# A change to a kernel

A Trainium2 kernel in raw Bass. Each change is traced through the code before it is run; then its result is given, and at the end why.

## The inputs

From the reference program:

~~~python
D_MODEL = 1024
BATCH = 1
SEQ = 256
DEPTH = 2
CHUNK = 64
Q_BLOCK = 128
EPS = 1e-6
N_A_LAYERS = DEPTH // 2
N_B_LAYERS = DEPTH - N_A_LAYERS
A_HEADS = 6
A_HEAD_DIM = 128
A_WIDTH = A_HEADS * A_HEAD_DIM
CONV_K = 4
B_HEADS = 6
QK_NOPE = 128
QK_ROPE = 64
V_HEAD = 128
Q_LORA = 256
KV_LORA = 256
B_WIDTH = B_HEADS * V_HEAD
ROPE_THETA = 10000.0
N_MEM = 256
MEM_HEADS = 4
MEM_HEAD_DIM = 64
MEM_WIDTH = MEM_HEADS * MEM_HEAD_DIM
D_FF = 2816
MIX_WIDTH = A_WIDTH + MEM_WIDTH
A_IN = 4 * A_WIDTH + 2 * A_HEADS + MEM_WIDTH
B_IN = Q_LORA + MEM_WIDTH
DEPTH_2 = 1
D_MIX = D_MODEL
W_POOL = D_MIX // 4
W_SCONV = D_MIX // 4
W_CONF = D_MIX // 4
W_ATTN = D_MIX // 4
POOL_WINDOWS = (2, 4, 8, 16)
N_POOL_GROUPS = len(POOL_WINDOWS)
POOL_GROUP = W_POOL // N_POOL_GROUPS
SCONV_K = 3
CONF_K = 31
N_HEADS = 4
HEAD_V = W_ATTN // N_HEADS
HEAD_QK = HEAD_V // 2
SPLIT_SIZES = (W_POOL, W_SCONV, W_SCONV, W_SCONV, W_CONF, W_CONF, W_ATTN, W_ATTN, W_ATTN)
D_IN = sum(SPLIT_SIZES)
def setup_inputs(seed=0):
    out = dict(first_inputs(seed))
    for name, value in second_inputs(seed + 1).items():
        if name != "x":
            out[name + "_2"] = value
    return out
def setup_inputs(seed=0):
    import zlib
    import numpy as np
    out = dict(_drawn_inputs(seed))
    spreads = {}
    factors = {'ffn1_norm': 3.597,
     'ffn2_norm': 4.316,
     'mem_norm': 8.0,
     'a_out_norm': 4.748,
     'b_q_norm': 8.0,
     'kv_in_norm': 8.0,
     'kv_lat_norm': 8.0,
     'conf_dw_b_2': 5.305,
     'conf_ln_g_2': 3.932,
     'conf_ln_b_2': 8.0,
     'q_norm_g_2': 4.413,
     'k_norm_g_2': 4.621,
     'lam_q2_2': 2.791,
     'lam_k2_2': 8.0,
     'subln_g_2': 3.512,
     'pool_scale_2': 2.743,
     'norm2_g_2': 3.075}
    for name, (base, spread) in spreads.items():
        noise = np.random.default_rng([zlib.crc32(name.encode()), seed]).standard_normal(out[name].shape)
        drawn = base * np.exp(spread * noise) if base else spread * noise
        out[name] = __import__('jax').numpy.asarray(drawn.astype(out[name].dtype))
    for name, factor in factors.items():
        out[name] = (out[name] * factor).astype(out[name].dtype)
    return out
~~~

## The kernel

This version passes the check below. Parts that the changes do not touch are left out, as marked.

~~~python
import concourse.bass as bass
from concourse import mybir
from contextlib import ExitStack
P = 128
SEQ = 256
TB = SEQ // P
D = 1024
KB = D // P
FF = 2816
CW = 256
STEPS = FF // CW
TILE = KB * CW
# ... lines 13 to 16 left out
HALF = 64
AH = 6
BH = 6
MH = 4
LEVELS = 6
# ... lines 22 to 48 left out
    at, where = 0, {}
# ... lines 50 to 54 left out
VERSIONS = ["ffn0", "ain", "mem", "out0", "ffn1", "ffn2", "bin", "out1", "ffn3", "in2", "out2", "ffn4"]
# ... lines 56 to 117 left out
    for part in IN2_ORDER:
# ... lines 119 to 124 left out
def program(nc, d, out):
# ... lines 126 to 133 left out
    version = {name: v for v, name in enumerate(VERSIONS)}
# ... lines 135 to 139 left out
    before = dict(zip(VERSIONS[1:], VERSIONS))
# ... lines 141 to 149 left out
    with ExitStack() as ctx:
        enter = ctx.enter_context
        def sb(name, shape, dt=f32):
            return enter(nc.sbuf_tensor(name, shape, dt))
        S = {n: enter(nc.semaphore(n)) for n in SEMS}
# ... lines 155 to 158 left out
        X = sb("x_res", [P, TB, D])
        T8 = sb("t8", [P, KB, SEQ])
# ... lines 161 to 174 left out
        SMALL = sb("small", [P, 256])
# ... lines 176 to 183 left out
        PS = enter(nc.psum_tensor("ps", [P, 8, 512], f32))
# ... lines 185 to 187 left out
        def con(name, a=0, n=None):
            lo, hi = CC[name]
            return CON[:, lo + a:(hi if n is None else lo + a + n)]
# ... lines 191 to 201 left out
        def bank(b, w=512):
            return PS[:, b, 0:w]
# ... lines 204 to 223 left out
        HW = TB * AH * HALF
        MT = G1[:, 0:HW].rearrange("p (a b) -> p a b", b=HALF)
        V0, ST = (area(Y0 + U + i * HW, AH, P) for i in range(2))
        AT = Y0 + 3 * U
# ... lines 228 to 231 left out
        LT = area(AT + 5 * HW, TB * AH, P)
        KSQ = area(AT + 5 * HW, AH, SEQ)
        XM, XT, P1 = (area(AT + (7 + i) * HW, TB * AH, HALF) for i in range(3))
# ... lines 235 to 334 left out
        def _(sp):
            for tb in range(TB):
                sp.dma_start(X[:, tb, 0:512], d["x"][tb * P:(tb + 1) * P, 0:512]).then_inc(S["x_loaded"], 16)
            sp.dma_start(RAW[:, 0, 0:TILE // 2], d["tiles"][0, :, 0:TILE // 2]).then_inc(S["w_first"], 16)
            sp.dma_start(RAW[:, 0, TILE // 2:], d["tiles"][0, :, TILE // 2:]).then_inc(w_loaded[0], 16)
            for tb in range(TB):
                sp.dma_start(X[:, tb, 512:], d["x"][tb * P:(tb + 1) * P, 512:]).then_inc(S["x_right"], 16)
# ... lines 342 to 345 left out
                sp.dma_start(RAW[:, n % RING, 0:w], d["tiles"][n, :, 0:w]).then_inc(w_loaded[n % RING], 16)
# ... lines 347 to 353 left out
        def _(act):
# ... lines 355 to 379 left out
            def norm(name):
                squares(X, MSV, x_ready(name))
                deviation(name)
            def operand_hi(name):
                act.wait_ge(S["tile_used"], last_use(name, 1))
                for p in range(4):
                    act.wait_ge(S["t8_ready"], 4 * t8_no[name] + p + 1)
                    nc.scalar.activation(XH[:, 2 * p:2 * p + 2, :], T8[:, 2 * p:2 * p + 2, :],
                                         ACT.Copy).then_inc(S["hi_ready"], 1)
            def turned_hi(name, u):
                half, tb = divmod(u, 2)
                if version[name]:
                    act.wait_ge(S["tile_used"], last_use(name, half))
                act.wait_ge(S["xt_ps"], 4 * turn_no[name] + u + 1)
                for k in range(4):
                    kb = 4 * half + k
# ... lines 396 to 402 stand in the diff
                        if tb == 0:
                            act.wait_ge(S["gu_ps"], STEPS * f + s + 1)
                        else:
                            act.wait_ge(S["tile_used"], n0 + 2 if s == 0 else n0 + 3 * s + 1)
                        if s == 0 and tb == 0 and name in SCALES:
                            act.wait_ge(S["norm_rs"], scale_no[name] + 1)
                        nc.scalar.activation(SG[:, tb, :], bank(gu_bank(s, tb), CW), ACT.Silu,
                                             scale=RSV[:, tb:tb + 1]).then_inc(S["sg_ready"], 1)
                def hidden_hi(s):
                    act.wait_ge(S["ht_ps"], STEPS * f + s + 1)
                    nc.scalar.activation(HH[:, 2 * (s % 2):2 * (s % 2) + 2, :], pairs(bank(6)), ACT.Copy).then_inc(S["h_hi"], 1)
                if name != "ffn0":
                    for u in range(4):
                        turned_hi(name, u)
                w_hi(n0 + 2)
                if first:
                    first()
# ... lines 420 to 426 stand in the diff
                    w_hi(n0 + 3 * s + 3)
                    if mid:
                        mid(s)
                    if s < STEPS - 1:
                        w_hi(n0 + 3 * s + 4)
                    hidden_hi(s)
                    if early:
                        early(s)
                w_hi(n0 + 3 * STEPS + 1)
# ... lines 436 to 438 left out
            nc.scalar.activation(TINY, con("ident", 0, 2), ACT.Copy)
# ... lines 440 to 451 left out
            def x_squares():
# ... lines 453 to 457 left out
                squares(X, MSV)
# ... lines 459 to 519 left out
            def values_out(r):
                act.wait_ge(S["vt_ps"], r + 1)
                for k in range(4):
                    tb, h = divmod(4 * r + k, AH)
# ... lines 524 to 526 left out
            def keys_out(r):
                act.wait_ge(S["vt_ps"], 5 - r)
                act.wait_ge(S["lvl_m"], 2 * LEVELS)
# ... lines 530 to 532 left out
                last.then_inc(S["vb_sb"], 1)
            def level_p1(s):
# ... lines 535 to 541 stand in the diff
            def mem_out(t):
                act.wait_ge(S["tile_used"], m0 + t + 1)
                dst = (MEM_K, MEM_V)[t % 2][t // 2]
                nc.scalar.activation(dst[:, :, :], pairs(bank(MEM_BANK[t])), ACT.Copy).then_inc(S["mem_evac"], 1)
            def m0_exp(u):
# ... lines 547 to 549 left out
                else:
                    act.wait_ge(S["act_ready"], 4 * version["mem"] + 4)
# ... lines 552 to 579 left out
            def heads_hi(k):
                tb, part = divmod(k, 2)
# ... lines 582 to 613 left out
            nc.scalar.activation(ED, PS[:, 7, 12:18], ACT.Exp).then_inc(S["gcol_sb"], 1)
# ... lines 615 to 633 left out
            nc.scalar.activation(SDK, PS[:, 7, 32:44], ACT.Sqrt, bias=EPS).then_inc(S["l2_sd"], 1)
# ... lines 635 to 641 left out
            nc.scalar.activation(LTS[0:HALF, :, :], LT[0:HALF, :, 0:HALF], ACT.Copy)
            nc.scalar.activation(LTS[HALF:P, :, :], LT[HALF:P, :, HALF:P], ACT.Copy).then_inc(S["lts_ready"], 1)
# ... lines 644 to 672 left out
            keys_out(1)
            act.wait_ge(S["ss_ps"], 2)
# ... lines 675 to 685 stand in the diff
                nc.scalar.activation(V0[:, 3 * hg:3 * hg + 3, :], heads(4 + hg), ACT.Copy).then_inc(S["vals_sb"], 1)
            m0_turned(1)
# ... lines 688 to 721 left out
                    nc.scalar.activation(SIN, ANG_S, ACT.Sin).then_inc(S["rope_tab"], 1)
                    nc.scalar.activation(COS, ANG_C, ACT.Sin).then_inc(S["rope_tab"], 1)
# ... lines 724 to 737 stand in the diff
                last = nc.scalar.activation(CK[:, tb, 2 * P + ROPE:], bank(7)[:, 2 * P:2 * P + ROPE], ACT.Copy, scale=r)
                link(last)
                nc.scalar.activation(CK[:, tb, 0:2 * P], bank(7, 2 * P), ACT.Copy, scale=r).then_inc(S["kv_sb"], 1)
            def kv_deviation():
# ... lines 742 to 768 stand in the diff
                elif s == 5:
# ... lines 770 to 788 stand in the diff
            n0 = tile0["bin"]
            norm("bin")
            act.wait_ge(S["tile_used"], n0 + 1)
            nc.scalar.activation(QM[:, :, :], PS[:, 5:7, 0:SEQ], ACT.Copy).then_inc(S["qm_ready"], 1)
# ... lines 793 to 946 left out
            def out2_hi(p):
                dst = HH[:, 2 * p:2 * p + 2, :] if p < 2 else XH[:, 4:6, :]
                j = 2 * OUT2_ORDER[p]
                nc.scalar.activation(dst, T8[:, j:j + 2, :], ACT.Copy).then_inc(S["hi_ready"], 1)
# ... lines 951 to 974 left out
            nc.scalar.activation(T8[:, 2:4, :], pairs(bank(3)), ACT.Copy).then_inc(S["mix_act"], 1)
# ... lines 976 to 1003 left out
        def _(dve):
# ... lines 1005 to 1009 left out
            def w_lo(n):
# ... lines 1011 to 1014 left out
                nc.vector.tensor_tensor(WL[:, n % RING, 0:w], RAW[:, n % RING, 0:w], WH[:, n % RING, 0:w],
                                        ALU.subtract).then_inc(S["w_split"], 1)
            def operand_lo_all(name):
                for p in range(4):
                    dve.wait_ge(S["hi_ready"], 4 * version[name] + p + 1)
                    nc.vector.tensor_tensor(XL[:, 2 * p:2 * p + 2, :], T8[:, 2 * p:2 * p + 2, :],
                                            XH[:, 2 * p:2 * p + 2, :], ALU.subtract).then_inc(S["act_ready"], 1)
            def turned_lo(name, u):
                half, tb = divmod(u, 2)
                dve.wait_ge(S["hi_ready"], 4 * version[name] + u + 1)
# ... lines 1025 to 1028 left out
                last.then_inc(S["act_ready"], 1)
# ... lines 1030 to 1042 left out
            def ffn(f, name, start, first=None, early=None):
                n0 = tile0[name]
                def hidden(s):
                    for tb in range(TB):
                        dve.wait_ge(S["sg_ready"], TB * (STEPS * f + s) + tb + 1)
                        nc.vector.scalar_tensor_tensor(out=HF[:, tb, :], in0=bank(gu_bank(s, tb))[:, CW:2 * CW],
                                                       scalar=RSV[:, tb:tb + 1], in1=SG[:, tb, :], op0=ALU.mult,
                                                       op1=ALU.mult).then_inc(S["h_raw"], 1)
                def hidden_lo(s):
                    dve.wait_ge(S["h_hi"], STEPS * f + s + 1)
                    half = slice(2 * (s % 2), 2 * (s % 2) + 2)
                    nc.vector.tensor_tensor(HL[:, half, :], pairs(bank(6)), HH[:, half, :], ALU.subtract).then_inc(S["h_ready"], 1)
                start()
                w_lo(n0 + 2)
                if first:
                    first()
                w_lo(n0 + 3)
                hidden(0)
                w_lo(n0 + 4)
                hidden_lo(0)
                for s in range(1, STEPS):
                    w_lo(n0 + 3 * s + 2)
                    hidden(s)
                    w_lo(n0 + 3 * s + 3)
                    if s < STEPS - 1:
                        w_lo(n0 + 3 * s + 4)
                    hidden_lo(s)
                    if early:
                        early(s)
# ... lines 1072 to 1123 left out
            ffn(0, "ffn0", ffn0_start, lambda: inverse("ffn0"), mem_normed)
# ... lines 1125 to 1135 left out
            def stacked(b, r=slice(0, P)):
                return PS[r, b, 0:AH * HALF].rearrange("p (a b) -> p a b", b=HALF)
# ... lines 1138 to 1149 left out
            def level_part(s, g):
                r = slice(AH * g, AH * g + AH)
# ... lines 1152 to 1170 stand in the diff
                for k in range(4):
                    m = 4 * r + k
# ... lines 1173 to 1175 left out
            def m0_maxima(u):
                c = slice(2 * u, 2 * u + 2)
                dve.wait_ge(S["att_s"], u + 1)
                link(nc.vector.tensor_reduce(M0MX[:, c], pairs(bank(2 + u % 2)), axis=AX.X, op=ALU.max))
                nc.vector.tensor_scalar(M0NM[:, c], M0MX[:, c], -MEM_SCALE, None, ALU.mult).then_inc(S["att_nm"], 1)
            def out_sums(tb):
                for hg in range(2):
                    h = slice(6 * tb + 3 * hg, 6 * tb + 3 * hg + 3)
                    dve.wait_ge(S["o_sq"], 2 * tb + hg + 1)
                    last = nc.vector.tensor_reduce(OMS[:, h], OSQ[:, tb, 3 * hg * P:(3 * hg + 3) * P].rearrange("p (a b) -> p a b", b=P),
                                                   axis=AX.X, op=ALU.add)
# ... lines 1187 to 1202 left out
            def heads_lo(k):
                tb, part = divmod(k, 2)
# ... lines 1205 to 1241 left out
            for r in range(3):
                dve.wait_ge(S["rows_ps"], r + 4)
                dve.wait_ge(S["e_sb"], r + 1)
                for k in range(4):
                    m = 4 * r + k
                    last = nc.vector.scalar_tensor_tensor(out=LT[:, m, :], in0=bank(4 + r)[:, k * P:(k + 1) * P], scalar=RK[:, m:m + 1],
# ... lines 1248 to 1250 left out
            for r in range(3):
                dve.wait_ge(S["rows_ps"], r + 7)
                dve.wait_ge(S["mats_ready"], r + 4)
                v = LT[:, 4 * r:4 * r + 4, :]
# ... lines 1255 to 1259 left out
            for g in range(2):
                r = slice(AH * g, AH * g + AH)
                dve.wait_ge(S["lvl_m"], g + 1)
                nc.vector.tensor_tensor(XT[:, r, :], over(con("ident64"), AH), MT[:, r, :], ALU.subtract).then_inc(S["lvl_xt"], 1)
            for g in range(2):
                r = slice(AH * g, AH * g + AH)
                dve.wait_ge(S["lvl_p1"], g + 1)
                nc.vector.tensor_tensor(XM[:, r, :], over(con("ident64"), AH), stacked(4 + g), ALU.subtract).then_inc(S["lvl_x"], 1)
            next_part(1)
            w_lo(n0 + 14)
            conv(3)
# ... lines 1271 to 1289 stand in the diff
            level_inverse(5)
            m0_maxima(2)
            dve.wait_ge(S["lvl_p1"], 14)
            for g in range(2):
                dve.wait_ge(S["lvl_zt"], 2 * (LEVELS - 1) + g + 1)
                nc.vector.tensor_scalar(LT[0:HALF, AH * g:AH * g + AH, HALF:P], stacked(6 + g, slice(0, HALF)), -1.0, None,
# ... lines 1296 to 1328 left out
            dve.wait_ge(S["hi_ready"], 4 * version["out0"] + 1)
            nc.vector.tensor_tensor(HL[:, 0:2, :], pairs(bank(0)), HH[:, 0:2, :], ALU.subtract).then_inc(S["act_ready"], 1)
            w_lo(n0 + 19)
            dve.wait_ge(S["hi_ready"], 4 * version["out0"] + 2)
            heads_lo(0)
            heads_lo(1).then_inc(S["act_ready"], 1)
            dve.wait_ge(S["hi_ready"], 4 * version["out0"] + 3)
            heads_lo(2).then_inc(S["act_ready"], 1)
            dve.wait_ge(S["hi_ready"], 4 * version["out0"] + 4)
            heads_lo(3).then_inc(S["act_ready"], 1)
# ... lines 1339 to 1341 left out
            def angles():
                dve.wait_ge(S["pos_loaded"], 16)
                link(nc.vector.tensor_copy(ANG, POSI))
                link(nc.vector.tensor_scalar(ANG, ANG, con("inv_freq"), None, ALU.mult))
                link(nc.vector.tensor_scalar(TURN, ANG, 1.0 / (2 * PI), ROUND, ALU.mult, ALU.add))
                link(nc.vector.tensor_scalar(TURN, TURN, -ROUND, None, ALU.add))
                for part in TWO_PI:
                    link(nc.vector.scalar_tensor_tensor(out=ANG, in0=TURN, scalar=-part, in1=ANG, op0=ALU.mult, op1=ALU.add))
# ... lines 1350 to 1354 left out
            ffn(1, "ffn1", lambda: after_pairs("out0", "ffn1"), lambda: inverse("ffn1"), lambda s: angles() if s == 1 else None)
            def kv_early(s):
# ... lines 1357 to 1360 left out
                        last = nc.vector.tensor_scalar(CK[:, tb, 0:2 * P], CK[:, tb, 0:2 * P], KRC[:, tb:tb + 1], None, ALU.mult)
                    last.then_inc(S["lat_f"], 1)
# ... lines 1363 to 1369 stand in the diff
                    nc.vector.tensor_tensor(KRZ[HALF:P, 1, :], KR[HALF:P, :], ROT[HALF:P, 0, :], ALU.add).then_inc(S["rope_done"], 1)
            ffn(2, "ffn2", lambda: after_ffn("ffn1", "ffn2"), lambda: inverse("ffn2"), kv_early)
            after_ffn("ffn2", "bin")
# ... lines 1373 to 1386 left out
            def m1_maxima(u):
                c = slice(2 * u, 2 * u + 2)
                dve.wait_ge(S["att_s"], MH + u + 1)
                link(nc.vector.tensor_reduce(M0MX[:, c], pairs(bank(5 - 2 * (u % 2))), axis=AX.X, op=ALU.max))
# ... lines 1391 to 1396 left out
            def ml_maxima(u):
                b = bank(5 - u % 2)
                dve.wait_ge(S["att_s"], 2 * MH + u + 1)
                link(nc.vector.memset(b[0:HALF, :].rearrange("p (a b) -> p a b", b=SEQ)[:, :, HALF:P], NEG))
                mx = ml(0, u, 3)
                link(nc.vector.tensor_reduce(mx, b[:, 0:3 * P].rearrange("p (a b) -> p a b", b=P), axis=AX.X, op=ALU.max))
# ... lines 1403 to 1411 left out
            def ml_lo(u):
                if u % 2:
                    dve.wait_ge(S["hi_ready"], 4 * version["out1"] + 2 + u // 2)
                else:
                    dve.wait_ge(S["att_hi"], u // 2 + 1)
                nc.vector.tensor_tensor(XL[:, u, :], bank(7, SEQ), XH[:, u, :], ALU.subtract).then_inc(S["act_ready" if u % 2 else "att_lo"], 1)
# ... lines 1418 to 1452 left out
            dve.wait_ge(S["hi_ready"], 4 * version["out1"] + 1)
            nc.vector.tensor_tensor(XL[:, 6:8, :], pairs(bank(7)), XH[:, 6:8, :], ALU.subtract).then_inc(S["act_ready"], 1)
# ... lines 1455 to 1479 left out
            def mixer_early(s):
                if s == 1:
# ... lines 1482 to 1486 left out
                    nc.vector.tensor_reduce(LAMS, LAMP[:, :, :], axis=AX.X, op=ALU.add).then_inc(S["lam_prod"], 1)
# ... lines 1488 to 1497 left out
            for tb in range(TB):
                nc.vector.tensor_tensor(T8T[:, tb, :], X[:, tb, :], G1[:, :], ALU.mult).then_inc(S["y_ready"], 1)
# ... lines 1500 to 1508 left out
            for tb in range(TB):
                nc.vector.tensor_scalar(X[:, tb, :], T8T[:, tb, :], MS1[:, tb:tb + 1], None, ALU.mult).then_inc(S["x_scaled"], 1)
# ... lines 1511 to 1565 left out
            for tb in range(TB):
                dve.wait_ge(S["qk_sq"], tb + 1)
                nc.vector.tensor_reduce(QSS[:, 16 * tb:16 * tb + 16], QSQ[:, tb, :].rearrange("p (a b) -> p a b", b=32),
                                        axis=AX.X, op=ALU.add).then_inc(S["qk_red"], 1)
# ... lines 1570 to 1583 left out
            def out2_lo(p):
                dve.wait_ge(S["hi_ready"], 4 * version["out2"] + p + 1)
# ... lines 1586 to 1588 left out
                nc.vector.tensor_tensor(lo[:, k, :], T8[:, j:j + 2, :], hi[:, k, :], ALU.subtract).then_inc(S["act_ready"], 1)
# ... lines 1590 to 1619 left out
            nc.vector.tensor_tensor(T8[:, 2:4, :], T8[:, 2:4, :], SC_, ALU.mult).then_inc(S["sconv_ready"], 1)
# ... lines 1621 to 1641 left out
            dve.wait_ge(S["hi_ready"], 4 * version["out2"] + 4)
            nc.vector.scalar_tensor_tensor(out=XL[:, 6:8, :], in0=pairs(bank(6)), scalar=SUBG[:, 0:1], in1=XH[:, 6:8, :],
                                           op0=ALU.mult, op1=ALU.subtract).then_inc(S["act_ready"], 1)
# ... lines 1645 to 1649 left out
        def _(pe):
            def f32mm(o, w, a, start=True, stop=True):
                return nc.tensor.matmul(o, w, a, start=start, stop=stop, skip_group_check=True)
# ... lines 1653 to 1660 left out
                    last = nc.tensor.transpose(bank(2 * tb + half)[:, k * P:(k + 1) * P], X[:, tb, kb * P:(kb + 1) * P], con("ident"))
# ... lines 1662 to 1672 left out
            def operand(name, kb):
                if name in TURNED and kb % 4 == 0:
                    pe.wait_ge(S["act_ready"], 4 * version[name] + kb // 2 + 2)
                elif name is not None and kb % 2 == 0:
                    pe.wait_ge(S["act_ready"], 4 * version[name] + kb // 2 + 1)
# ... lines 1678 to 1688 left out
            def opening_by_feature(name, n, outs):
                v = 4 * version[name]
                tile_ready(n)
                for g in range(2):
# ... lines 1693 to 1701 left out
                    pe.wait_ge(S["act_ready"], v + 2 * g + 2)
# ... lines 1703 to 1727 left out
            def ffn(f, name, after=None, extra=None, more=None):
                n0 = tile0[name]
                def gate_up(s, g):
                    n = (n0 if s == 0 else n0 + 3 * s - 1) + g
                    tile_ready(n)
                    for tb in range(TB):
                        if s >= 2 and g == 0:
                            pe.wait_ge(S["h_raw"], TB * (STEPS * f + s - 1) + tb + 1)
                        if s == 0:
                            pe.wait_ge(S["act_ready"], 4 * version[name] + 2 * g + tb + 1)
# ... lines 1738 to 1742 left out
                def opening(g):
# ... lines 1744 to 1757 left out
                    for tb in range(TB):
                        pe.wait_ge(S["act_ready"], v + tb)
# ... lines 1760 to 1766 left out
                def starting(g):
# ... lines 1768 to 1784 left out
                    for tb in range(TB):
                        pe.wait_ge(S["act_ready"], 2 * g + tb + 1)
# ... lines 1787 to 1850 left out
            def out_pairs(name, t, us, first, closing=None):
# ... lines 1852 to 1854 left out
                for u in us:
# ... lines 1856 to 1859 left out
                    if name == "out0":
                        pe.wait_ge(S["act_ready"], 4 * version[name] + (1 if t == 0 else 2 if tb == 0 else 4 if p == 2 else 3))
                    else:
                        pe.wait_ge(S["act_ready"], 4 * version[name] + t + 1)
# ... lines 1864 to 1888 left out
            def queries_decays(g):
                n = n0 + g
                tile_ready(n)
                for tb in range(TB):
                    t = slice(tb * P, (tb + 1) * P)
                    pe.wait_ge(S["hi_ready"], 4 * version["ain"] + 2 * g + tb + 1)
# ... lines 1895 to 1900 left out
                for tb in range(TB):
                    t = slice(tb * P, (tb + 1) * P)
                    pe.wait_ge(S["act_ready"], 4 * version["ain"] + 2 * g + tb + 1)
# ... lines 1904 to 1950 left out
            def col(b, k, w=P):
                return bank(b)[:, k * w:(k + 1) * w]
            def decay_sums():
# ... lines 1954 to 1957 left out
                f32mm(PS[:, 7, 2 * AH:3 * AH], con("after"), GG[:, 0:AH]).then_inc(S["gcol_ps"], 1)
# ... lines 1959 to 1988 left out
            def turn_values(r):
# ... lines 1990 to 1992 left out
                elif r == 1:
# ... lines 1994 to 1996 left out
                for k in range(4):
                    tb, h = divmod(4 * r + k, AH)
                    last = nc.tensor.transpose(col(VT_BANK[r], k), Yv[:, h, tb * P:(tb + 1) * P], con("ident"))
                last.then_inc(S["vt_ps"], 1)
            def turn_keys(r):
                pe.wait_ge(S["qd_ready"], 3 - r)
                for h in range(4 * r, min(4 * r + 4, AH)):
# ... lines 2004 to 2008 left out
                    last = nc.tensor.transpose(col(r, h - 4 * r), Yk[:, h, 0:P], con("ident"))
                last.then_inc(S["vt_ps"], 1)
            def query_products(r):
# ... lines 2012 to 2014 left out
                elif r == 1:
# ... lines 2016 to 2019 left out
                for k in range(4):
                    tb, h = divmod(4 * r + k, AH)
                    t = slice(tb * P, (tb + 1) * P)
                    if r == 2:
                        length(QSQ0, 1, SEQ, 2 * k)
                        length(QSQ0, 1, SEQ, 2 * k + 1)
# ... lines 2026 to 2067 stand in the diff
                elif u == 1:
                    pe.wait_ge(S["gate_sb"], 2)
# ... lines 2070 to 2075 left out
            def m0_turn(u):
# ... lines 2077 to 2082 left out
                for kb in range(TB):
                    for q in range(TB):
                        last = nc.tensor.transpose(bank(1)[:, kb * SEQ + q * P:kb * SEQ + (q + 1) * P],
                                                   M0S[u % 2][:, q, kb * P:(kb + 1) * P], con("ident"))
# ... lines 2087 to 2098 left out
            def first_values(hg):
                if hg == 0:
                    pe.wait_ge(S["xtf_diag"], 1)
                    pe.wait_ge(S["xtf_low"], 1)
                    pe.wait_ge(S["lvl_p1sb"], 12)
# ... lines 2104 to 2137 left out
            def turn_heads(tb):
                if tb == 0:
                    pe.wait_ge(S["os_sb"], 2)
                for part in range(2):
                    pe.wait_ge(S["og_ready"], 2 * tb + part + 1)
                    for h in range(4 * part, 4 + 2 * part):
                        last = nc.tensor.transpose(col((6 if tb == 0 else 4) + part, h % 4), OG[:, tb, h * P:(h + 1) * P], con("ident"))
# ... lines 2145 to 2152 left out
            for b in range(2):
                for tb in range(TB):
                    last = nc.tensor.transpose(bank(7)[:, b * SEQ + tb * P:b * SEQ + (tb + 1) * P], QMT[:, tb, b * P:(b + 1) * P], con("ident"))
# ... lines 2156 to 2185 left out
            turn_group(4)
            group(5, 0, 1)
# ... lines 2188 to 2214 stand in the diff
            m0_scores(3)
            m0_values(0)
# ... lines 2217 to 2239 left out
            for b in range(2):
                for tb in range(TB):
                    last = nc.tensor.transpose(bank(0)[:, b * SEQ + tb * P:b * SEQ + (tb + 1) * P], OM[:, tb, b * P:(b + 1) * P], con("ident"))
# ... lines 2243 to 2246 left out
            turn_heads(1)
            for t in range(3):
# ... lines 2249 to 2262 stand in the diff
                for kb in range(KB):
                    last = f32mm(bank(7, 2 * P + ROPE), T8[:, kb, tb * P:(tb + 1) * P], KVD[:, kb, :], kb == 0, kb == KB - 1)
                last.then_inc(S["kv_ps"], 1)
            def kv_turn_rope():
                pe.wait_ge(S["kv_sb"], 6)
                for tb in range(TB):
                    last = nc.tensor.transpose(bank(7)[:, tb * P:(tb + 1) * P], CK[:, tb, 2 * P:], con("ident"))
                last.then_inc(S["kv_ps"], 1)
            def kv_swap():
                pe.wait_ge(S["kv_sb"], 7)
                f32mm(bank(7, SEQ), con("swap"), KR).then_inc(S["kv_ps"], 1)
            def kv_turn_latent():
                pe.wait_ge(S["lat_f"], 1)
                pe.wait_ge(S["rope_done"], 1)
                for b in range(2):
                    for tb in range(TB):
                        last = nc.tensor.transpose(bank(7)[:, b * SEQ + tb * P:b * SEQ + (tb + 1) * P], CK[:, tb, b * P:(b + 1) * P], con("ident"))
                last.then_inc(S["kv_ps"], 1)
            def kv_keys(j):
                pe.wait_ge(S["kv_sb"], 8 + j)
# ... lines 2283 to 2286 left out
                last.then_inc(S["kv_ps"], 1)
            def kv_values(j):
                pe.wait_ge(S["kv_sb"], 11 + j)
# ... lines 2290 to 2292 left out
                else:
                    for tb in range(TB):
                        for kb in range(2):
                            last = f32mm(bank(7)[:, tb * SEQ:(tb + 1) * SEQ], LAT[:, kb, tb * P:(tb + 1) * P],
# ... lines 2297 to 2304 stand in the diff
                    kv_turn_rope()
                elif s == 5:
# ... lines 2307 to 2318 stand in the diff
                elif s in (5, 6):
                    kv_keys(2 * s - 10)
                elif s == 7:
                    kv_values(1)
            ffn(2, "ffn2", "bin", kv_extra, kv_more)
# ... lines 2324 to 2333 left out
            def latent_lengths():
                pe.wait_ge(S["lat_sq"], 1)
                for tb in range(TB):
                    for b in range(2):
                        last = f32mm(PS[:, 4, tb:tb + 1], LSQ[:, b, tb * P:(tb + 1) * P], con("ones", 0, 1), b == 0, b == 1)
# ... lines 2339 to 2353 left out
            def swap(j):
                pe.wait_ge(S["uq_evac"], (2, 4, 6)[j])
                f32mm(bank((1, 4, 1)[j])[:, SEQ:], con("swap"), QR[:, j, :]).then_inc(S["uq_ps"], 1)
# ... lines 2357 to 2394 left out
                    last = nc.tensor.transpose(bank(6)[:, i * P:(i + 1) * P], MLE[u % 3][:, i * P:(i + 1) * P], con("ident"))
                last.then_inc(S["att_t"], 1)
            def ml_values(u):
# ... lines 2398 to 2400 left out
                else:
                    pe.wait_ge(S["act_ready"], 4 * version["out1"] + 1 + u // 2)
# ... lines 2403 to 2440 left out
                    last = nc.tensor.transpose(bank(7)[:, b * SEQ + tb * P:b * SEQ + (tb + 1) * P], OM1[:, tb, b * P:(b + 1) * P], con("ident"))
# ... lines 2442 to 2490 left out
                    last = nc.tensor.transpose(bank(6)[:, i * P:(i + 1) * P], DF_S[u % 2][:, 0, i * P:(i + 1) * P], con("ident"))
# ... lines 2492 to 2555 left out
                        last = nc.tensor.transpose(bank(6)[:, b * SEQ + tb * P:b * SEQ + (tb + 1) * P], CN[:, tb, b * P:(b + 1) * P], con("ident"))
# ... lines 2557 to 2559 left out
            def out2(p, units):
                n = tile0["out2"] + p
                if 0 in units:
                    tile_ready(n)
                    pe.wait_ge(S["act_ready"], 4 * version["out2"] + p + 1)
# ... lines 2565 to 2600 left out
            for b in range(2):
                for tb in range(TB):
                    last = nc.tensor.transpose(bank(6)[:, b * SEQ + tb * P:b * SEQ + (tb + 1) * P], OT[:, tb, b * P:(b + 1) * P], con("ident"))
            last.then_inc(S["mix_ps"], 1)
            out2(3, range(4))
            ffn(4, "ffn4", "end")
        @block.gpsimd
        def _(pool):
# ... lines 2609 to 2611 left out
                ins.then_inc(S["pool_step"], 1)
                pool.wait_ge(S["pool_step"], step[0])
# ... lines 2614 to 2620 stand in the diff
            pool.dma_start(bass.AP(bias_rows, 0, [[ROW + 1, P], [2 * SEQ, MH], [1, 2 * SEQ]]), BROW).then_inc(S["bias_dma"], 16)
            pool.wait_ge(S["bias_dma"], 16)
# ... lines 2623 to 2701 left out
~~~

## The check

Each version is built for the chip and then run in the instruction-level simulator with its race detector on. The run must end, and the outputs must be finite and agree with the reference within bounds. A version can fail by a data race, a semaphore race, a deadlock, NaN or inf, wrong values, a read of memory that it has not written, or a refusal by the build. The simulator fills memory that was never written with NaN and refuses most reads of bytes that still belong to an earlier tile.

## Change 1, to the kernel above

~~~diff
--- before.py
+++ after.py
@@ -396,7 +396,7 @@
                     last = nc.scalar.activation(XH[:, kb, tb * P:(tb + 1) * P], bank(2 * tb + half)[:, k * P:(k + 1) * P],
                                                 ACT.Copy, scale=gain(name, kb))
                 last.then_inc(S["hi_ready"], 1)
-            def ffn(f, name, first=None, early=None, mid=None):
+            def ffn(f, name, first=None, early=None, mid=None, still=None):
                 n0 = tile0[name]
                 def gate(s):
                     for tb in range(TB):
@@ -420,7 +420,11 @@
                 w_hi(n0 + 3)
                 gate(0)
                 w_hi(n0 + 4)
+                if still:
+                    still(0)
                 hidden_hi(0)
+                if still:
+                    still(1)
                 for s in range(1, STEPS):
                     w_hi(n0 + 3 * s + 2)
                     gate(s)
@@ -535,7 +539,7 @@
                 for g in range(2):
                     act.wait_ge(S["lvl_p1"], 2 * s + g + 1)
                     if s > 1:
-                        act.wait_ge(S["lvl_zt"], 2 * (s - 2) + g + 1)
+                        act.wait_ge(S["lvl_z"], 2 * (s - 1))
                     r = slice(HALF, P) if s == LEVELS else slice(0, P)
                     nc.scalar.activation(P1[r, 6 * g:6 * g + 6, :], PS[r, 4 + g, 0:6 * HALF].rearrange("p (a b) -> p a b", b=HALF),
                                          ACT.Copy).then_inc(S["lvl_p1sb"], 1)
@@ -675,11 +679,12 @@
             nc.scalar.activation(SDQ, PS[:, 1, SEQ:SEQ + 12], ACT.Copy).then_inc(S["l2_sd"], 1)
             keys_out(0)
             level_p1(6)
+            act.wait_ge(S["lvl_zt"], 2 * LEVELS - 2)
+            for r in (slice(0, HALF), slice(HALF, P)):
+                last = nc.scalar.activation(LT[r, :, r].rearrange("p (g k) c -> p g k c", g=2),
+                                            PS[r, 6:8, 0:AH * HALF].rearrange("p g (k c) -> p g k c", c=HALF), ACT.Copy)
+            last.then_inc(S["xtf_diag"], 1)
             m0_turned(0)
-            act.wait_ge(S["lvl_xt"], 12)
-            act.wait_ge(S["lvl_p1"], 14)
-            nc.scalar.activation(LT[0:HALF, :, 0:HALF], XT[0:HALF, :, :], ACT.Copy)
-            nc.scalar.activation(LT[HALF:P, :, HALF:P], XT[HALF:P, :, :], ACT.Copy).then_inc(S["xtf_diag"], 1)
             m0_exp(2)
             for hg in range(2):
                 act.wait_ge(S["vals_ps"], hg + 1)
@@ -724,14 +729,14 @@
             ffn(1, "ffn1", lambda: norm("ffn1"), sines)
             def kv_turned(u):
                 half, tb = divmod(u, 2)
-                act.wait_ge(S["kv_ps"], u + 1)
+                act.wait_ge(S["act_ready"], 4 * version["ffn2"] + u + 1)
                 for k in range(4):
                     kb = 4 * half + k
-                    last = nc.scalar.activation(T8[:, kb, tb * P:(tb + 1) * P], bank(7)[:, k * P:(k + 1) * P], ACT.Copy,
+                    last = nc.scalar.activation(T8[:, kb, tb * P:(tb + 1) * P], bank(2 * tb + half)[:, k * P:(k + 1) * P], ACT.Copy,
                                                 scale=par("kv_in_norm", kb, 1))
                 last.then_inc(S["kv_sb"], 1)
             def kv_down(tb):
-                act.wait_ge(S["kv_ps"], 5 + tb)
+                act.wait_ge(S["kv_ps"], 1 + tb)
                 r = RSV[:, tb:tb + 1]
                 nc.scalar.activation(CK[:, tb, 0:2 * P], bank(7, 2 * P), ACT.Square, scale=r, accum_out=KSS[:, tb:tb + 1])
                 nc.scalar.activation(CK[:, tb, 2 * P:2 * P + ROPE], bank(7)[:, 2 * P:2 * P + ROPE], ACT.Copy, scale=r)
@@ -742,27 +747,28 @@
                 act.wait_ge(S["kv_sb"], 6)
                 nc.scalar.activation(KSS, KSS, ACT.Sqrt, bias=EPS, scale=1.0 / (2 * P)).then_inc(S["lat_sd"], 1)
             def kv_rope():
-                act.wait_ge(S["kv_ps"], 7)
+                act.wait_ge(S["kv_ps"], 3)
                 nc.scalar.activation(KR, bank(7, SEQ), ACT.Copy).then_inc(S["kv_sb"], 1)
             def kv_latent():
-                act.wait_ge(S["kv_ps"], 9)
+                act.wait_ge(S["kv_ps"], 5)
                 for b in range(2):
                     last = nc.scalar.activation(LAT[:, b, :], bank(7)[:, b * SEQ:(b + 1) * SEQ], ACT.Copy, scale=par("kv_lat_norm", b, 1))
                 last.then_inc(S["kv_sb"], 1)
             def kv_keys(j):
-                act.wait_ge(S["kv_ps"], 10 + j)
+                act.wait_ge(S["kv_ps"], 6 + j)
                 nc.scalar.activation(KN[:, 2 * j:2 * j + 2, :], pairs(bank(7)), ACT.Copy).then_inc(S["kv_sb"], 1)
             def kv_values(j):
-                act.wait_ge(S["kv_ps"], 13 + j)
+                act.wait_ge(S["kv_ps"], 9 + j)
                 if j < 2:
                     dst, src = VM[:, j, 0:4, :].rearrange("p a b -> p (a b)"), bank(7)
                 else:
                     dst, src = VM[:, :, 4:6, :].rearrange("p a b c -> p a (b c)"), pairs(bank(7))
                 nc.scalar.activation(dst, src, ACT.Copy).then_inc(S["kv_sb"], 1)
+            def kv_still(part):
+                kv_turned(2 * part)
+                kv_turned(2 * part + 1)
             def kv_mid(s):
-                if s <= 2:
-                    kv_turned(2 * s - 2)
-                elif s == 3:
+                if s == 3:
                     kv_down(0)
                 elif s == 4:
                     kv_rope()
@@ -770,19 +776,17 @@
                     kv_latent()
                 elif s == 6:
                     kv_keys(1)
-                elif s <= 8:
+                elif 7 <= s <= 8:
                     kv_values(2 * s - 14)
             def kv_early(s):
-                if s <= 2:
-                    kv_turned(2 * s - 1)
-                elif s == 3:
+                if s == 3:
                     kv_down(1)
                     kv_deviation()
                 elif s in (5, 6):
                     kv_keys(2 * s - 10)
                 elif s == 7:
                     kv_values(1)
-            ffn(2, "ffn2", lambda: norm("ffn2"), kv_early, kv_mid)
+            ffn(2, "ffn2", lambda: norm("ffn2"), kv_early, kv_mid, kv_still)
             for u in range(4):
                 turned_hi("bin", u)
             w_hi(tile0["bin"] + 2)
@@ -1152,19 +1156,19 @@
                 nc.vector.tensor_tensor(MT[:, r, :], LTS[:, r, :], over(con("level", s * HALF, HALF), AH), ALU.mult).then_inc(S["lvl_m"], 1)
             def next_part(s):
                 for g in range(2):
-                    dve.wait_ge(S["lvl_p1"], 2 * (s - 1) + g + 1)
+                    dve.wait_ge(S["lvl_p1"], 2 * (s - 1) + (g + 1 if s < 3 else 2))
                     if s == 1:
                         dve.wait_ge(S["lvl_xt"], g + 1)
                     level_part(s, g)
             def level_inverse(s):
                 for g in range(2):
-                    r = slice(AH * g, AH * g + AH)
+                    x = XM[:, AH * g:AH * g + AH, :] if s == 1 else XM.rearrange("p (k e) c -> p e k c", e=2)[:, g, :, :]
                     dve.wait_ge(S["lvl_z"], 2 * (s - 1) + g + 1)
-                    nc.vector.tensor_tensor(XM[:, r, :], XM[:, r, :], stacked(4 + g), ALU.subtract).then_inc(S["lvl_x"], 1)
+                    nc.vector.tensor_tensor(x, x, stacked(4 + g), ALU.subtract).then_inc(S["lvl_x"], 1)
+            def level_turned(s):
                 for g in range(2):
-                    r = slice(AH * g, AH * g + AH)
                     dve.wait_ge(S["lvl_zt"], 2 * (s - 1) + g + 1)
-                    nc.vector.tensor_tensor(XT[:, r, :], XT[:, r, :], stacked(6 + g), ALU.subtract).then_inc(S["lvl_xt"], 1)
+                    nc.vector.tensor_copy(XT[:, AH * g:AH * g + AH, :], stacked(6 + g)).then_inc(S["lvl_xt"], 1)
             def query_decay(r):
                 dve.wait_ge(S["qkt_ps"], r + 1)
                 dve.wait_ge(S["mats_ready"], r + 4)
@@ -1271,19 +1275,23 @@
             next_part(2)
             level_inverse(1)
             w_lo(n0 + 15)
+            level_turned(1)
             conv(4)
             next_part(3)
             operand_lo_all("mem")
             level_inverse(2)
             w_lo(n0 + 16)
+            level_turned(2)
             next_part(4)
             level_inverse(3)
             w_lo(n0 + 17)
             next_part(5)
+            level_turned(3)
             query_decay(0)
             level_inverse(4)
             query_decay(1)
             m0_maxima(0)
+            level_turned(4)
             m0_maxima(1)
             query_decay(2)
             w_lo(n0 + 18)
@@ -1363,7 +1371,7 @@
                 if s == 4:
                     link(nc.vector.memset(KRZ, 0.0))
                     dve.wait_ge(S["rope_tab"], 2)
-                    dve.wait_ge(S["kv_ps"], 8)
+                    dve.wait_ge(S["kv_ps"], 4)
                     nc.vector.tensor_tensor(ROT[:, 0, :], SIN, bank(7, SEQ), ALU.mult)
                     link(nc.vector.tensor_tensor(KR, KR, COS, ALU.mult))
                     nc.vector.tensor_tensor(KRZ[0:HALF, 0, :], KR[0:HALF, :], ROT[0:HALF, 0, :], ALU.add)
@@ -2026,42 +2034,76 @@
                     last = f32mm(col(QKT_BANK[r], k), Yk[:, h, t], Yq[:, h, t])
                 last.then_inc(S["qkt_ps"], 1)
             HALVES = (slice(0, HALF), slice(HALF, P))
+            CROSS = ((0, 0), (1, 1), (0, 1), (1, 0))
+            def small(b, r, k):
+                return PS[HALVES[r], b, k * HALF:(k + 1) * HALF]
             def level_first(s):
                 for g in range(2):
+                    if 2 <= s < LEVELS:
+                        if g:
+                            break
+                        pe.wait_ge(S["lvl_m"], 2 * s + 2)
+                        pe.wait_ge(S["lvl_x"], 2 * s)
+                        for k in range(AH):
+                            for c, e in CROSS:
+                                r, m = HALVES[c], 2 * k + e
+                                last = f32mm(small(4 + c, e, k), MT[r, m, :], XM[r, m, :])
+                                if k == AH - 1 and (c, e) in CROSS[2:]:
+                                    last.then_inc(S["lvl_p1"], 1)
+                        break
                     if s < LEVELS:
                         pe.wait_ge(S["lvl_m"], 2 * s + g + 1)
                     if s:
-                        pe.wait_ge(S["lvl_x"], 2 * (s - 1) + g + 1)
+                        pe.wait_ge(S["lvl_x"], 2 * s if s == LEVELS else g + 1)
                     for k in range(AH):
                         m = AH * g + k
                         if s == LEVELS:
-                            last = f32mm(PS[HALF:P, 4 + g, k * HALF:(k + 1) * HALF], LT[0:HALF, m, HALF:P], XM[0:HALF, m, :])
+                            last = f32mm(small(4 + g, 1, k), LT[0:HALF, m, HALF:P], XM[0:HALF, m, :])
                             continue
-                        for r in HALVES:
-                            last = f32mm(PS[r, 4 + g, k * HALF:(k + 1) * HALF], MT[r, m, :], XM[r, m, :] if s else con("ident64")[r, :])
+                        for c, r in enumerate(HALVES):
+                            last = f32mm(small(4 + g, c, k), MT[r, m, :], XM[r, m, :] if s else con("ident64")[r, :])
                     last.then_inc(S["lvl_p1"], 1)
+            def level_turn(s):
+                for b in range(2):
+                    for k in range(AH // 2):
+                        if s < LEVELS - 1:
+                            m = AH * b + 2 * k
+                            last = nc.tensor.transpose(col(6 + b, k), XM[:, m:m + 2, :].rearrange("p a b -> p (a b)"), con("ident"))
+                    if s == LEVELS - 1:
+                        for k in range(AH):
+                            for c, r in enumerate(HALVES):
+                                last = f32mm(small(6 + b, c, k), XM[r, AH * b + k, :], con("ident64")[r, :])
+                    last.then_inc(S["lvl_zt"], 1)
             def level_second(s):
                 if s == 1:
                     pe.wait_ge(S["vb_sb"], 2)
                 for g in range(2):
+                    if 2 <= s < LEVELS:
+                        if g:
+                            break
+                        pe.wait_ge(S["lvl_p1sb"], 2 * s)
+                        pe.wait_ge(S["lvl_xt"], 2 * s)
+                        for k in range(AH):
+                            for e, c in CROSS:
+                                r = HALVES[e]
+                                last = f32mm(small(4 + e, c, k), XT[r, 2 * k + c, :], P1[r, AH * c + k, :])
+                                if k == AH - 1 and (e, c) in CROSS[2:]:
+                                    last.then_inc(S["lvl_z"], 1)
+                        break
                     pe.wait_ge(S["lvl_p1sb"], 2 * (s - 1) + g + 1)
-                    pe.wait_ge(S["lvl_xt"], 2 * (s - 1) + g + 1)
                     if s == LEVELS:
+                        pe.wait_ge(S["xtf_diag"], 1)
                         for k in range(AH):
                             m = AH * g + k
-                            last = f32mm(PS[0:HALF, 6 + g, k * HALF:(k + 1) * HALF], P1[HALF:P, m, :], XT[HALF:P, m, :])
+                            last = f32mm(small(6 + g, 0, k), P1[HALF:P, m, :], LT[HALF:P, m, HALF:P])
                         last.then_inc(S["lvl_zt"], 1)
                         continue
+                    pe.wait_ge(S["lvl_xt"], 2 * (s - 1) + g + 1)
                     for k in range(AH):
-                        for r in HALVES:
+                        for c, r in enumerate(HALVES):
                             m = AH * g + k
-                            last = f32mm(PS[r, 4 + g, k * HALF:(k + 1) * HALF], XT[r, m, :], P1[r, m, :])
+                            last = f32mm(small(4 + g, c, k), XT[r, m, :], P1[r, m, :])
                     last.then_inc(S["lvl_z"], 1)
-                    for k in range(AH):
-                        for r in HALVES:
-                            m = AH * g + k
-                            last = f32mm(PS[r, 6 + g, k * HALF:(k + 1) * HALF], P1[r, m, :], XT[r, m, :])
-                    last.then_inc(S["lvl_zt"], 1)
             def m0_scores(u):
                 if u == 0:
                     pe.wait_ge(S["mem_evac"], 2)
@@ -2188,27 +2230,32 @@
             level_second(1)
             group(5, 1, 0)
             level_first(2)
+            level_turn(1)
             turn_values(2)
             group(5, 1, 1)
             level_second(2)
             memory(0, 0)
             level_first(3)
+            level_turn(2)
             memory(0, 1)
             level_second(3)
             memory(1, 0)
             level_first(4)
+            level_turn(3)
             query_products(0)
             memory(1, 1)
             level_second(4)
             query_products(1)
             m0_scores(0)
             level_first(5)
+            level_turn(4)
             m0_scores(1)
             query_products(2)
             turn_keys(1)
             level_second(5)
             turn_keys(0)
             level_first(6)
+            level_turn(5)
             m0_turn(0)
             m0_scores(2)
             level_second(6)
@@ -2249,14 +2296,6 @@
                 out_pairs("out0", t, range(4), t == 0).then_inc(S["tile_used"], 1)
             out_pairs("out0", 3, range(4), False, "ffn1")
             ffn(1, "ffn1", "ffn2")
-            def kv_turn(u):
-                half, tb = divmod(u, 2)
-                if u:
-                    pe.wait_ge(S["kv_sb"], u)
-                for k in range(4):
-                    kb = 4 * half + k
-                    last = nc.tensor.transpose(bank(7)[:, k * P:(k + 1) * P], X[:, tb, kb * P:(kb + 1) * P], con("ident"))
-                last.then_inc(S["kv_ps"], 1)
             def kv_down(tb):
                 pe.wait_ge(S["kv_loaded"], 32)
                 pe.wait_ge(S["kv_sb"], 4 + tb)
@@ -2297,8 +2336,8 @@
                                          KVU[:, kb, (BH + 4) * P:], kb == 0, kb == 1)
                 last.then_inc(S["kv_ps"], 1)
             def kv_extra(s):
-                if s <= 2:
-                    kv_turn(2 * s - 2)
+                if s == 1:
+                    pe.wait_ge(S["kv_sb"], 4)
                 elif s == 3:
                     kv_down(0)
                 elif s == 4:
@@ -2307,12 +2346,10 @@
                     kv_turn_latent()
                 elif s == 6:
                     kv_keys(1)
-                elif s <= 8:
+                elif 7 <= s <= 8:
                     kv_values(2 * s - 14)
             def kv_more(s):
-                if s <= 2:
-                    kv_turn(2 * s - 1)
-                elif s == 3:
+                if s == 3:
                     kv_down(1)
                 elif s == 4:
                     kv_swap()
@@ -2614,7 +2651,7 @@
             pool.wait_ge(S["tile_used"], ends["out0"])
             pool.dma_start(KVD, d["w_dkv"].rearrange("p (a b) -> p a b", b=2 * P + ROPE)).then_inc(S["kv_loaded"], 16)
             pool.dma_start(KVU, d["w_ukv"].rearrange("p (a b) -> p a b", b=2 * BH * P)).then_inc(S["kv_loaded"], 16)
-            pool.wait_ge(S["kv_ps"], 15)
+            pool.wait_ge(S["kv_ps"], 11)
             pool.dma_start(RELB[:, :], d["rel_bias"]).then_inc(S["table_loaded"], 16)
             pool.dma_start(TABLE, d["rel_table"]).then_inc(S["table_loaded"], 16)
             pool.wait_ge(S["bias_row"], MH)
~~~

### Trace

1. Hunks in order.
 - ACT `ffn` gains `still`, called before and after `hidden_hi(0)`.
 - `level_p1` waits on `lvl_z` instead of `lvl_zt`.
 - `xtf_diag` is now filled from banks 6 and 7 and moves before `m0_turned(0)`.
 - `kv_turned` reads `bank(2 * tb + half)` instead of bank 7 and waits on `act_ready`; `kv_ps` thresholds drop by 4; `kv_still` is added.
 - DVE: `next_part` waits for both increments from s=3; `level_inverse` takes strided XM; new `level_turned` copies banks 6/7 to XT.
 - DVE `kv_ps` 8 becomes 4.
 - PE: `level_first`/`level_second` are crossed for levels 2 to 5; `level_turn` is new; `kv_turn` is removed, with its `kv_sb` waits; `kv_extra(1)` waits `kv_sb` 4.
 - Pool: `kv_ps` 15 becomes 11.

2. Is the crossed product the right one? `level_first(s)` with (c,e) multiplies `MT[r, m, :]` by `XM[r, m, :]`, r=HALVES[c], m=2k+e, into `small(4 + c, e, k)`. `level_p1` copies bank 4+g to `P1[:, 6g:6g+6]`, so block (c, 2k+e) sits at P1[half e, 6c+k]. `level_second` pairs `XT[r, 2 * k + c, :]`, r=HALVES[e], with `P1[r, AH * c + k, :]`, into `small(4 + e, c, k)`. The DVE view `"p (k e) c -> p e k c"` at e=g subtracts bank 4+g from XM[half c, 2k+e]: the same block.

3. Does XT hold the transpose at that place? `level_turn` transposes `XM[:, m:m+2, :]` as [128,128], m=6b+2k, to columns k*128 of bank 6+b. Row (e, column), column c*64+row receives XM[half c, m+e]. `stacked(6 + g)` makes that slot 2k+c, so XT[half e, 6b+2k+c] is the transpose of block (c, 6b+2k+e). With 3b+k as the pair number this is exactly what `level_second` reads. Level 1 still uses the old layout on both sides, and `x` is sliced by g there.

4. Do two row tiles meet in one bank? In the crossed loops row tile c writes only bank 4+c (first) and row tile e only bank 4+e (second). The Trainium skill's PSUM page warns of different row tiles in one bank and quadrant. `level_turn(5)` uses both row tiles in bank 6+b, but on partitions of their own half, so different quadrants. No pair collides.

5. Are the increments placed after the bank they announce? At k=5, (0,1) increments first, then (1,0). Bank 4's products are (0,0) and (0,1); the TensorE page states matmuls complete in program order. So the odd count announces bank 4 and the even one bank 5, as `level_p1` (2s+g+1) and `level_inverse` (2(s-1)+g+1) expect.

6. Semaphore totals.
 - `lvl_x`: 2 initially, 2 per level: 4 after level 1. `level_first(2)` waits 4, (5) waits 10, (6) waits 12.
 - `lvl_xt`: 2, then `level_turned(1..4)`: 10. `level_second(2)` waits 4, (5) waits 10. The visible waits for 12 are gone.
 - `lvl_zt`: `level_turn(1..5)` gives 10, level 6 gives 12. ACT waits 10; DVE waits 11 and 12.
 - `lvl_p1`: 14 at the end; `lvl_z`: 10, which `level_p1(6)` waits for.
 - `lvl_m`: 12, and `level_first(5)` waits 12.
 All agree.

7. Overwrites. MT for level 3: `next_part(3)` waits `lvl_p1` 6, all of `level_first(2)`. P1 at level s waits `lvl_z` 2(s-1), so `level_second(s-1)` has read it. XT overwritten by `level_turned(s)`: it waits on `level_turn(s)`, behind `level_second(s)` on PE. XM rewritten in `level_inverse(s)`: `level_turn(s-1)` and `level_first(s)` precede the `lvl_z` producers. Banks 6/7 rewritten by `level_turn(s)`: `level_second(s)` waited `lvl_xt` 2s, the previous copy. Each order is carried by a wait.

8. The final level. `level_turn(5)` writes XM[c, 6b+k] transposed at half c of bank 6+b; ACT's 4-D copy places it at `LT[r, :, r]`, index g*6+k. `level_second(6)` waits `xtf_diag` before it reads `LT[HALF:P, m, HALF:P]` and before it overwrites banks 6/7. Off-diagonal LT, read by `level_first(6)`, is not touched. ACT and DVE write disjoint LT parts. `first_values` still waits `xtf_diag`, `xtf_low` and `lvl_p1sb` 12.

9. Does the new DVE order lock? `level_turned(1)` needs `level_turn(1)`, behind `group(5, 1, 0)` and `level_first(2)`; the latter needs only `next_part(2)` and `level_inverse(1)`, both earlier on DVE. Whether `group(5, 1, 0)` needs `conv(4)` is in lines left out. `level_turned(2)` follows `w_lo(n0 + 16)`; `memory(0, 0)` follows `operand_lo_all("mem")`, also earlier. `level_turned(3)` precedes `level_inverse(4)`, whose PE producer waits `lvl_xt` 8: satisfied. `level_turned(4)` follows `m0_maxima(0)`, and PE issues `m0_scores(0)` before `level_first(5)`. On ACT, `xtf_diag` needs `level_turn(5)`, which needs nothing from `m0_turned(0)`. No cycle appears in print.

10. Do banks 6/7 have other users in the interval? The banks of `turn_values(2)` and `query_products` are left out. The earlier code wrote these banks in `level_second(1..5)`, among the same calls, so nothing printed shows a new sharer.

11. kv counts. PE now increments: down 1, 2; rope 3; swap 4; latent 5; keys 6 to 8; values 9 to 11. ACT waits 1+tb, 3, 5, 6+j, 9+j; DVE 4; Pool 11. `kv_sb` keeps its four turned increments, so `kv_down` at 4+tb holds.

12. Does `kv_turned` find the data? `turned_hi` reads `bank(2 * tb + half)[:, k * P:(k + 1) * P]` for the same u and kb; `kv_turned` takes the same slice with the other scale. `4 * version["ffn2"] + u + 1` on `act_ready` places it after DVE's `turned_lo`, so ACT and DVE do not read the bank together. T8 then carries the transposed X with the kv gain, as `kv_down` needs.

13. Can PE overwrite banks 0 to 3 too soon, or wait for ever? `kv_extra(1)` waits `kv_sb` 4, reached in `still(1)` after `hidden_hi(0)`, which needs PE's turn of hidden 0. The earlier code had `kv_extra(3)` wait for `kv_sb` 4, produced by `kv_early(2)` after `hidden_hi(2)`; PE therefore turned hidden s-1 before `extra(s)`. The same order at s=1 meets the wait. Whether `extra(1)` stands before the first down product into those banks lies in the omitted PE loop; the wait is placed for that purpose and no printed line contradicts it.

14. Weighing: layouts, counts and overwrites all agree. The riskiest access is ACT's late read of banks 0 to 3, closed by `pe.wait_ge(S["kv_sb"], 4)` subject to the omitted loop. Next is the reuse of banks 6/7 after `level_turn`, closed by `lvl_xt` and `xtf_diag`. The forecast is a pass.

Verdict before the run: it passes the check (chance of passing: 80 in 100).

### Result

The version passed the check. It also gave the right result on a Trainium2 chip.

## Why change 1 passed

A near version failed with a data race:

~~~text
PsumBankConflict: PSUM bank conflict (core 0): PE WRITE(ps) and the earlier PE WRITE(ps) both use PSUM bank 4, partitions 64-95, and nothing orders them: the earlier instruction is PE instruction #1381 and engine PE is only synchronized with PE instructions through #1355. PSUM collision: two Tensor Engine matmuls from different row tiles (stationary operands at SBUF partitions 64 and 0, tiling mode 64x64) write the same PSUM bank quadrant (partitions 64-127 and 64-127) without ordering. The PE array runs different row tiles of one tiling mode concurrently; on trn2 this is NRT error 1004 (PSUM_COLLISION) at 4 or more fp32 columns per matmul and silently wrong sums at 1-2 columns.
[cut]
~~~

From that version to this one:

~~~diff
--- before.py
+++ after.py
@@ -540,5 +540,5 @@
                     act.wait_ge(S["lvl_p1"], 2 * s + g + 1)
                     if s > 1:
-                        act.wait_ge(S["lvl_z"], 2 * (s - 2) + g + 1)
+                        act.wait_ge(S["lvl_z"], 2 * (s - 1))
                     r = slice(HALF, P) if s == LEVELS else slice(0, P)
                     nc.scalar.activation(P1[r, 6 * g:6 * g + 6, :], PS[r, 4 + g, 0:6 * HALF].rearrange("p (a b) -> p a b", b=HALF),
@@ -1157,5 +1157,5 @@
             def next_part(s):
                 for g in range(2):
-                    dve.wait_ge(S["lvl_p1"], 2 * (s - 1) + g + 1)
+                    dve.wait_ge(S["lvl_p1"], 2 * (s - 1) + (g + 1 if s < 3 else 2))
                     if s == 1:
                         dve.wait_ge(S["lvl_xt"], g + 1)
@@ -1163,7 +1163,7 @@
             def level_inverse(s):
                 for g in range(2):
-                    r = slice(AH * g, AH * g + AH)
+                    x = XM[:, AH * g:AH * g + AH, :] if s == 1 else XM.rearrange("p (k e) c -> p e k c", e=2)[:, g, :, :]
                     dve.wait_ge(S["lvl_z"], 2 * (s - 1) + g + 1)
-                    nc.vector.tensor_tensor(XM[:, r, :], XM[:, r, :], stacked(4 + g), ALU.subtract).then_inc(S["lvl_x"], 1)
+                    nc.vector.tensor_tensor(x, x, stacked(4 + g), ALU.subtract).then_inc(S["lvl_x"], 1)
             def level_turned(s):
                 for g in range(2):
@@ -2040,31 +2040,38 @@
             def level_first(s):
                 for g in range(2):
+                    if 2 <= s < LEVELS:
+                        if g:
+                            break
+                        pe.wait_ge(S["lvl_m"], 2 * s + 2)
+                        pe.wait_ge(S["lvl_x"], 2 * s)
+                        for k in range(AH):
+                            for c, e in CROSS:
+                                r, m = HALVES[c], 2 * k + e
+                                last = f32mm(small(4 + c, e, k), MT[r, m, :], XM[r, m, :])
+                                if k == AH - 1 and (c, e) in CROSS[2:]:
+                                    last.then_inc(S["lvl_p1"], 1)
+                        break
                     if s < LEVELS:
                         pe.wait_ge(S["lvl_m"], 2 * s + g + 1)
                     if s:
-                        pe.wait_ge(S["lvl_x"], 2 * (s - 1) + g + 1)
-                    for q in range(AH // 2):
-                        for c, e in CROSS:
-                            k, m, r = 2 * q + e, AH * g + 2 * q + e, HALVES[c]
-                            if s == LEVELS:
-                                if c == 0:
-                                    last = f32mm(small(4 + g, 1, k), LT[0:HALF, m, HALF:P], XM[0:HALF, m, :])
-                            elif s == 0:
-                                last = f32mm(small(4 + g, c, k), MT[r, m, :], con("ident64")[r, :])
-                            elif s == 1:
-                                last = f32mm(small(4 + g, c, k), MT[r, m, :], XM[r, m, :])
-                            else:
-                                last = f32mm(small(4 + g, e, 2 * q + c), MT[r, m, :], XM[r, m, :])
+                        pe.wait_ge(S["lvl_x"], 2 * s if s == LEVELS else g + 1)
+                    for k in range(AH):
+                        m = AH * g + k
+                        if s == LEVELS:
+                            last = f32mm(small(4 + g, 1, k), LT[0:HALF, m, HALF:P], XM[0:HALF, m, :])
+                            continue
+                        for c, r in enumerate(HALVES):
+                            last = f32mm(small(4 + g, c, k), MT[r, m, :], XM[r, m, :] if s else con("ident64")[r, :])
                     last.then_inc(S["lvl_p1"], 1)
             def level_turn(s):
-                for g in range(2):
-                    for q in range(AH // 2):
+                for b in range(2):
+                    for k in range(AH // 2):
                         if s < LEVELS - 1:
-                            x = XM[:, AH * g + 2 * q:AH * g + 2 * q + 2, :].rearrange("p a b -> p (a b)")
-                            last = nc.tensor.transpose(bank(6 + g)[:, q * P:(q + 1) * P], x, con("ident"))
-                        else:
-                            for c, e in CROSS:
-                                k, r = 2 * q + e, HALVES[c]
-                                last = f32mm(small(6 + g, c, k), XM[r, AH * g + k, :], con("ident64")[r, :])
+                            m = AH * b + 2 * k
+                            last = nc.tensor.transpose(col(6 + b, k), XM[:, m:m + 2, :].rearrange("p a b -> p (a b)"), con("ident"))
+                    if s == LEVELS - 1:
+                        for k in range(AH):
+                            for c, r in enumerate(HALVES):
+                                last = f32mm(small(6 + b, c, k), XM[r, AH * b + k, :], con("ident64")[r, :])
                     last.then_inc(S["lvl_zt"], 1)
             def level_second(s):
@@ -2072,4 +2079,16 @@
                     pe.wait_ge(S["vb_sb"], 2)
                 for g in range(2):
+                    if 2 <= s < LEVELS:
+                        if g:
+                            break
+                        pe.wait_ge(S["lvl_p1sb"], 2 * s)
+                        pe.wait_ge(S["lvl_xt"], 2 * s)
+                        for k in range(AH):
+                            for e, c in CROSS:
+                                r = HALVES[e]
+                                last = f32mm(small(4 + e, c, k), XT[r, 2 * k + c, :], P1[r, AH * c + k, :])
+                                if k == AH - 1 and (e, c) in CROSS[2:]:
+                                    last.then_inc(S["lvl_z"], 1)
+                        break
                     pe.wait_ge(S["lvl_p1sb"], 2 * (s - 1) + g + 1)
                     if s == LEVELS:
@@ -2081,8 +2100,7 @@
                         continue
                     pe.wait_ge(S["lvl_xt"], 2 * (s - 1) + g + 1)
-                    for q in range(AH // 2):
-                        for c, e in CROSS:
-                            k = 2 * q + e
-                            r, m = (HALVES[c], AH * g + k) if s == 1 else (HALVES[e], AH * g + 2 * q + c)
+                    for k in range(AH):
+                        for c, r in enumerate(HALVES):
+                            m = AH * g + k
                             last = f32mm(small(4 + g, c, k), XT[r, m, :], P1[r, m, :])
                     last.then_inc(S["lvl_z"], 1)
~~~

The likeliest break was the crossed product of levels 2 to 5. It moves a block from one partition half to the other, so the stationary operand's half (the row tile) and the output's half (the column tile) differ in two of the four `CROSS` pairs. Two row tiles can then write the same half.

In the near version the output was `small(4 + g, e, 2 * q + c)` with operands at `HALVES[c]`. For one g, (c,e) = (0,1) and (1,1) both wrote the upper half of bank 4+g from SBUF partitions 0 and 64. The message names this: bank 4, "stationary operands at SBUF partitions 64 and 0", partitions 64-127 for both. The near `level_second` had the same shape, with operands at `HALVES[e]` and output `small(4 + g, c, k)`; the message does not say which of the two loops its pair is from.

This version takes the bank from the row tile: `small(4 + c, e, k)` and `small(4 + e, c, k)`. Each of banks 4 and 5 receives one row tile only. The rule is in the message and in the Trainium skill's PSUM page: different row tiles of one tiling mode may not write one bank and quadrant unordered.

In `level_first` each bank now holds products of all twelve matrices, six in each output half, where it held the six matrices of one `g`, and in `level_second` each group of six in `P1` is read by products into both banks; a group is finished only when both banks are, so the waits widen to match: `2 * (s - 1)` on `lvl_z` and `(g + 1 if s < 3 else 2)` on `lvl_p1`.

The trace in hindsight. The forecast was right. Step 4 decided it: one row tile per bank, the near version's fault exactly; steps 2, 3 and 5 carry the layout and the announcement of each bank. Step 11's printed numbers recount: `kv_ps` 1, 2, 3, 4, 5, 6 to 8, 9 to 11. Step 6's totals recount too: `lvl_x` 12, `lvl_xt` 10, `lvl_zt` 12, `lvl_p1` 14, `lvl_z` 10. Step 7 names `level_second(s-1)` as P1's reader, and the wait `2 * (s - 1)` covers it. Steps 9, 10 and 13 rested on left-out lines (`group`, the value and query banks, the PE feed-forward loop); the pass settles those doubts for the simulator, and the correct chip result agrees.

To carry over. When a matmul's output half no longer follows its stationary operand's half, list the row tile, bank and output half of every product between waits, and check that no bank half receives two row tiles. If the bank assignment changes to ensure this, recheck each wait that announced the old bank grouping.
